# A change to a kernel

A Trainium2 kernel in Tile. Each change is traced through the code before it is run; then its result is given, and at the end why.

## The inputs

From the reference program:

~~~python
D_MODEL = 1024
BATCH = 1
SEQ = 256
DEPTH = 2
GRID_W = 64
CHUNK = 128
EPS = 1e-6
MIX_WIDTH = D_MODEL
RET_HEADS = 8
RET_DH = (MIX_WIDTH // 2) // RET_HEADS
RET_WIDTH = RET_HEADS * RET_DH
ROPE_BASE = 10000.0
NA_HEADS = 8
NA_DH = (MIX_WIDTH // 2) // NA_HEADS
NA_WIDTH = NA_HEADS * NA_DH
NA_WIN_R = 8
NA_WIN_C = 16
NA_QBLK = 16
AB_IN_DIM = 4 * RET_WIDTH + 3 * NA_WIDTH
SSD_INNER = 2 * D_MODEL
SSD_HEADDIM = 64
SSD_HEADS = SSD_INNER // SSD_HEADDIM
SSD_GROUPS = 4
SSD_HPG = SSD_HEADS // SSD_GROUPS
SSD_STATE = 128
SSD_CONV = 5
SSD_XBC = SSD_INNER + 2 * SSD_GROUPS * SSD_STATE
SSD_IN_DIM = SSD_INNER + SSD_XBC + 2 * SSD_HEADS
FFN_DIM = 2816
FFN_CONV = 3
N_EVEN = (DEPTH + 1) // 2
N_ODD = DEPTH // 2
DEPTH_2 = 1
HEAD_DIM = 64
MOBA_HEADS = 8
NSA_HEADS = 8
NSA_GROUPS = 2
NSA_HPG = NSA_HEADS // NSA_GROUPS
N_HEADS_TOTAL = MOBA_HEADS + NSA_HEADS
MOBA_WIDTH = MOBA_HEADS * HEAD_DIM
NSA_WIDTH = NSA_HEADS * HEAD_DIM
NSA_KV_WIDTH = NSA_GROUPS * HEAD_DIM
def setup_inputs(seed=0):
    out = dict(first_inputs(seed))
    for name, value in second_inputs(seed + 1).items():
        if name != "x":
            out[name + "_2"] = value
    return out
def setup_inputs(seed=0):
    import zlib
    import numpy as np
    out = dict(_drawn_inputs(seed))
    spreads = {}
    factors = {'c_conv_b': 3.436,
     'norm_w_2': 5.67,
     'q_norm_a_2': 8.0,
     'k_norm_a_2': 8.0,
     'q_norm_b_2': 8.0,
     'k_norm_cmp_2': 8.0,
     'k_norm_sel_2': 8.0,
     'k_norm_win_2': 8.0,
     'cmp_pos_k_2': 8.0,
     'cmp_w1_k_2': 4.325,
     'cmp_w2_k_2': 4.534,
     'cmp_pos_v_2': 8.0,
     'rel_bias_2': 3.754}
    for name, (base, spread) in spreads.items():
        noise = np.random.default_rng([zlib.crc32(name.encode()), seed]).standard_normal(out[name].shape)
        drawn = base * np.exp(spread * noise) if base else spread * noise
        out[name] = jnp.asarray(drawn.astype(out[name].dtype))
    for name, factor in factors.items():
        out[name] = (out[name] * factor).astype(out[name].dtype)
    return out
~~~

## The kernel

This version passes the check below. Parts that the changes do not touch are left out, as marked.

~~~python
import math
from contextlib import ExitStack
import numpy as np
import concourse.bass as bass
import concourse.tile as tile
from concourse import mybir
from concourse._compat import with_exitstack
import concourse._compat as _compat
def _warn_once_fixed(msg, *args, **kwargs):
    kwargs.pop("level", None)
_compat.warn_once_per_call_stack = _warn_once_fixed
_compat.log.warn_once_per_call_stack = _warn_once_fixed
try:
    import concourse.bass as _b
    _b.log.warn_once_per_call_stack = _warn_once_fixed
except Exception:
    pass
F32 = mybir.dt.float32
F32R = mybir.dt.float32r
BF = mybir.dt.bfloat16
AF = mybir.ActivationFunctionType
OP = mybir.AluOpType
AX = mybir.AxisListType
S = 256
D = 1024
FFN = 2816
EPS = 1e-6
NEG = -1e30
WU = 1072
AH = [200, 700]
TAGS = {"raw": 4, "whi": 5, "wlo": 5, "big": 18, "att": 12, "sq": 2, "xn": 2, "yc": 3, "pj": 3, "qtr": 6,
        "gain": 2, "sm": 16, "st": 12, "cw": 2}
PTAGS = {"acc": 2, "o": 2, "sc": 4}
class Program:
    LOOK = 64
    FUNCS = {"Exp": ("e",), "Tanh": ("e", "s", "g"), "Silu": ("s",), "Gelu_apprx_tanh": ("g",)}
    LAT = {"PE": 200, "DVE": 150, "ACT": 150, "POOL": 150, "DMA": 100}
    LAT_PE = 270
    LAT_SAME = {"PE": 0, "DVE": 130, "ACT": 140, "POOL": 60}
    def __init__(self, tc):
        self.tc, self.nc = tc, tc.nc
        self.ops, self.tiles, self.tags = [], {}, {}
        self.masks = {}
        self.shift, self.ahead = 0, AH[1]
    def pool(self, pool, tag, bufs):
        self.tags[tag] = {"pool": pool, "bufs": bufs, "queue": []}
    def tile(self, tag, shape, dtype, name):
        t = self.tags[tag]["pool"].tile(list(shape), dtype, name=name, tag=tag, bufs=self.tags[tag]["bufs"])
        pitch = 1
        for s in shape[1:]:
            pitch *= s
        self.tiles[t.tensor.name] = {"tag": tag, "pitch": pitch, "w": [], "r": [], "ops": [],
                                     "whole": t.space != bass.MemoryType.SB}
        self.tags[tag]["queue"].append(t.tensor.name)
        return t
    def region(self, ap):
        name = getattr(ap.tensor, "name", None)
        info = self.tiles.get(name)
        if info is None:
            return None
        if info["whole"]:
# ... lines 62 to 65 left out
        mask = self.masks.get(key)
        if mask is None:
            offs, run = [off], 1
            inner = dims[1:]
            if inner and inner[-1][0] == 1:
                run = inner[-1][1]
                inner = inner[:-1]
# ... lines 73 to 80 left out
    def add(self, eng, method, args, kw):
        aps = [a for a in list(args) + list(kw.values()) if isinstance(a, bass.AP)]
        out = kw["out"] if "out" in kw else args[0]
        outs = [out] + ([kw["accum_out"]] if kw.get("accum_out") is not None else [])
        ins = [a for a in aps if not any(a is o for o in outs)]
        if method == "matmul" and not kw.get("start", True):
            ins.append(out)
        i = len(self.ops)
        deps = set()
        reads = [r for r in map(self.region, ins) if r]
        writes = [r for r in map(self.region, outs) if r]
        for n, a, b, m in reads:
            for j, a2, b2, m2 in self.tiles[n]["w"]:
                if a < b2 and a2 < b and m & m2:
                    deps.add(j)
        for n, a, b, m in writes:
            t = self.tiles[n]
            for kind in ("w", "r"):
                keep = []
                for e in t[kind]:
                    j, a2, b2, m2 = e
                    if a < b2 and a2 < b and m & m2:
                        deps.add(j)
                        if a <= a2 and b2 <= b and not m2 & ~m:
                            continue
                    keep.append(e)
                t[kind] = keep
        deps.discard(i)
        names = {r[0] for r in reads + writes}
        for r in reads:
            self.tiles[r[0]]["r"].append((i,) + r[1:])
        for r in writes:
            self.tiles[r[0]]["w"].append((i,) + r[1:])
        for n in names:
            self.tiles[n]["ops"].append(i)
        e, cost, size, busy = self.price(eng, method, out, ins, kw, args)
        func = self.FUNCS.get(str(args[2]).split(".")[-1]) if method == "activation" else None
        self.ops.append({"eng": e, "call": (eng, method, args, kw), "deps": deps, "cost": cost, "size": size,
                         "busy": busy, "func": func, "tiles": names, "key": len(self.ops) + self.shift,
                         "ahead": self.ahead})
    def price(self, eng, method, out, ins, kw, args):
# ... lines 122 to 129 left out
        if eng == "PE":
# ... lines 131 to 135 left out
            return eng, passes * (max(c, out.shape[0] / 1.2) + 2.5), 0, passes * c
        ptr = sum(1 for a in ins if a.shape[-1] == 1 and len(a.shape) == 2 and n > 1)
        big = [a for a in ins if not (a.shape[-1] == 1 and len(a.shape) == 2)]
        psum = any(a.space == bass.MemoryType.PSUM for a in ins)
        if eng == "ACT":
            c = n / 1.2 + (51 if psum else 93) + 93 * ptr
            if kw.get("accum_out") is not None:
                c += 93
        elif eng == "DVE":
            nin = n
            for a in big:
# ... lines 147 to 149 left out
                nin = max(nin, k)
            fast = method in ("tensor_copy", "tensor_scalar", "memset") and not psum and len(big) <= 1
            c = nin / (1.92 if fast else 0.96) + 68 + 61 * (ptr > 0)
            if method == "reciprocal":
# ... lines 154 to 160 left out
    def run(ap):
        n = 1
        for st, k in reversed([tuple(x) for x in (ap.ap if ap.space == bass.MemoryType.DRAM else ap.ap[1:])]):
            if st != n and k > 1:
                break
            n *= k
        return n
# ... lines 168 to 176 left out
        def lat(a, b):
            if a == b:
                return self.LAT_SAME.get(a, 0)
            return self.LAT_PE if b == "PE" and a != "SP" else self.LAT[a]
# ... lines 181 to 198 left out
        def offer(i):
            for n in ops[i]["tiles"]:
                if n in alive:
                    continue
                tag = self.tiles[n]["tag"]
                if tile_pos[n] != tag_next[tag] or not tag_free[tag]:
                    parked[tag].setdefault(n, []).append(i)
                    return
            heapq.heappush(avail[ops[i]["eng"]], (prio[i], i))
        def unpark(tag):
            k = tag_next[tag]
            q = queues[tag]
            if k < len(q) and tag_free[tag] and q[k] in parked[tag]:
                for i in parked[tag].pop(q[k]):
                    offer(i)
        def tile_time(o, t):
            for n in o["tiles"]:
                if n not in alive:
                    f = tag_free[self.tiles[n]["tag"]]
                    t = max(t, min(f) if f else 0)
            return t
# ... lines 220 to 294 left out
    def pe_before(self, i):
        while i and self.ops[i]["eng"] != "PE":
            i -= 1
        return i
    def priority(self):
        return [o["key"] for o in self.ops]
    def emit(self):
        nc = self.nc
        eng = {"PE": nc.tensor, "ACT": nc.scalar, "DVE": nc.vector, "POOL": nc.gpsimd, "SP": nc.sync}
        order = self.schedule()
        with self.tc.manual_schedule():
            for i in order:
                e, method, args, kw = self.ops[i]["call"]
                getattr(eng[e], method)(*args, **kw)
class Engine:
    def __init__(self, prog, name):
        self.prog, self.name = prog, name
    def __getattr__(self, method):
        return lambda *a, **k: self.prog.add(self.name, method, a, k)
@with_exitstack
def build(ctx: ExitStack, tc: tile.TileContext, A: dict, out: bass.AP):
    P = Program(tc)
    PE, ACT, DVE, POOL, SP = (Engine(P, n) for n in ("PE", "ACT", "DVE", "POOL", "SP"))
    SB, PS, DR = bass.MemoryType.SB, bass.MemoryType.PSUM, bass.MemoryType.DRAM
    sbuf = ctx.enter_context(tc.tile_pool(name="sbuf", bufs=1))
    psum = ctx.enter_context(tc.tile_pool(name="psum", bufs=1, space=PS))
    dram = ctx.enter_context(tc.tile_pool(name="dram", bufs=1, space=DR))
# ... lines 322 to 325 left out
    def one(shape, name, dtype=F32, pool=None):
        P.pool(pool or sbuf, name, 1)
        return P.tile(name, shape, dtype, name)
    def big(name, shape=(128, 1024), dtype=F32):
        return P.tile("big", shape, dtype, name)
    def half(name, shape=(128, 512), dtype=F32, tag="att"):
        return P.tile(tag, shape, dtype, name)
    def quarter(name, shape=(128, 256), dtype=F32):
        return P.tile("qtr", shape, dtype, name)
    def small(name, n, p=128, tag="sm"):
        return P.tile(tag, (p, n), F32, name)
    def bank(tag, name):
        return P.tile(tag, (128, 512), F32, name)
    def brow(ap, n):
        return bass.AP(tensor=ap.tensor, offset=ap.offset, ap=[[0, 128], [1, n]])
    xt = [one((128, D), f"xt{i}") for i in range(2)]
    xin = A["x"].rearrange("b (t p) d -> p (b t) d", p=128)
    for tt in range(2):
        SP.dma_start(xt[tt], xin[:, tt])
    ident = one((128, 128), "ident")
    SP.dma_start(ident, A["c_ident"])
    mhalf = one((128, 8), "mhalf")
    DVE.memset(mhalf, -0.5)
    share = [0.0, 0.0]
    def load_w(w, k0, nk, c0, n):
        per = max(1, WU // n)
        parts = []
        for a in range(0, nk, per):
            b = min(nk, a + per)
            sz = (b - a) * n
            raw = P.tile("raw", (128, WU), F32, "raw")[:, :sz]
            SP.dma_start(raw.rearrange("p (k n) -> p k n", n=n),
                         w[(k0 + a) * 128:(k0 + b) * 128, c0:c0 + n].rearrange("(k p) n -> p k n", p=128))
            hv = P.tile("whi", (128, WU), F32R, "whi")[:, :sz]
            lv = P.tile("wlo", (128, WU), F32R, "wlo")[:, :sz]
            ACT.activation(hv, raw, AF.Copy)
            share[0] += share[1]
            (POOL if share[0] >= 1 else DVE).tensor_tensor(lv, raw, hv.bitcast(F32), op=OP.subtract)
# ... lines 364 to 366 left out
            for k in range(b - a):
                parts.append((hv[:, k, :], lv[:, k, :]))
        return parts
    def mm3(ps, sh, sl, mh, ml, start, stop):
        PE.matmul(ps, sh, mh, start=start, stop=False)
        PE.matmul(ps, sh, ml, start=False, stop=False)
        PE.matmul(ps, sl, mh, start=False, stop=stop)
    class Split:
        def __init__(self, name, nk):
            self.h, self.l = [], []
            for k in range(0, nk, 4):
                n = min(4, nk - k)
                self.h.append(big(f"{name}h{k}", (128, n, S), F32R))
                self.l.append(big(f"{name}l{k}", (128, n, S), F32R))
        def __call__(self, k):
            return self.h[k // 4][:, k % 4, :], self.l[k // 4][:, k % 4, :]
        def four(self, k, ts):
            return self.h[k // 4][:, :, ts], self.l[k // 4][:, :, ts]
    def split_to(ps, hl):
        ACT.activation(hl[0], ps, AF.Copy)
        DVE.tensor_tensor(hl[1], ps, hl[0].bitcast(F32), op=OP.subtract)
    def transpose4(src, tag="sc"):
        ps = bank(tag, "tps").rearrange("p (k t) -> p k t", k=4)
        for k in range(4):
            PE.transpose(ps[:, k, :], src[:, k * 128:(k + 1) * 128], ident)
        return ps
    def tsl(tt):
        return slice(tt * 128, (tt + 1) * 128)
    def proj_a(hT, w, c0, n, consumer, k_tiles=8, lead=False):
        ps = [bank("acc", "pa"), bank("acc", "pa")]
        if lead:
            parts = load_w(w, 0, k_tiles, c0, n)
            for tt in range(2):
                for k in range(k_tiles):
                    h, lo = hT(k)
                    mm3(ps[tt][:, :n], h[:, tsl(tt)], lo[:, tsl(tt)], parts[k][0], parts[k][1],
                        k == 0, k == k_tiles - 1)
            for tt in range(2):
                consumer(tt, ps[tt][:, :n])
            return
        hk = k_tiles // 2
        for k0 in (0, hk):
            parts = load_w(w, k0, hk, c0, n)
            if k0 == 0:
                order = [(i, tt) for i in range(hk) for tt in range(2)]
            else:
                order = [(i, tt) for tt in range(2) for i in range(hk)]
            for i, tt in order:
                h, lo = hT(k0 + i)
                mm3(ps[tt][:, :n], h[:, tsl(tt)], lo[:, tsl(tt)], parts[i][0], parts[i][1],
                    k0 + i == 0, k0 + i == k_tiles - 1)
        for tt in range(2):
            consumer(tt, ps[tt][:, :n])
    def proj_b(hT, w, c0, consumer, tag="acc"):
        ps = bank(tag, "pb").rearrange("p (b t) -> p b t", b=2)
        parts = load_w(w, 0, 8, c0, 256)
        for b in range(2):
            cs = slice(b * 128, (b + 1) * 128)
            for k in range(8):
                h, lo = hT(k)
                mm3(ps[:, b, :], parts[k][0][:, cs], parts[k][1][:, cs], h, lo, k == 0, k == 7)
        consumer(ps)
    def rstd_of(ss, n, scale, eps):
        v = small("rv", n)
        DVE.tensor_scalar(v, ss, scale, eps, op0=OP.mult, op1=OP.add)
        return power(v, n)
    def power(v, n, p=128):
        r = small("rs", n, p)
        POOL.tensor_tensor(r, v, mhalf[:p, :n], op=OP.pow)
        return r
    def gain(ap, name):
        g = P.tile("gain", (128, D), F32, name)
        SP.dma_start(g, brow(ap, D))
        return g
    def rstd_model(parts):
        ss, v = small("ss", 2), small("rv", 1)
        for i, p in enumerate(parts):
            sq = half("sq", tag="sq")
            ACT.activation(sq, p, AF.Square, scale=1.0 / 32, accum_out=ss[:, i:i + 1])
        DVE.scalar_tensor_tensor(v, ss[:, 0:1], EPS, ss[:, 1:2], op0=OP.add, op1=OP.add)
        return power(v, 1)
    def halves(t):
        return [t[:, nh * 512:(nh + 1) * 512] for nh in range(2)]
    def prenorm(hT, g, tt):
        r = rstd_model(halves(xt[tt]))
        for nh in range(2):
            xn = half("xn", tag="xn")
            DVE.scalar_tensor_tensor(xn, halves(xt[tt])[nh], r, halves(g)[nh], op0=OP.mult, op1=OP.mult)
            split_to(transpose4(xn), hT.four(nh * 4, tsl(tt)))
    def postnorm(ps, g, tt):
        r = rstd_model(ps)
        for nh in range(2):
            t = half("xn", tag="xn")
            xs = halves(xt[tt])[nh]
            DVE.scalar_tensor_tensor(t, ps[nh], r, halves(g)[nh], op0=OP.mult, op1=OP.mult)
            (POOL if nh == 0 else DVE).tensor_tensor(xs, xs, t, op=OP.add)
    def between(po, gp, gn, name):
        hT = Split(name, 8)
        for tt in range(2):
            if po is not None:
                postnorm(po.ps[tt], gp, tt)
            prenorm(hT, gn, tt)
        return hT
    class OutProj:
        def __init__(self, src, w, n):
            a, b = [bank("acc", "po") for _ in range(2)], [bank("o", "po") for _ in range(2)]
            self.ps = [[a[tt], b[tt]] for tt in range(2)]
            self.src, self.w = src, w
            self.left = {nh: n for nh in range(2)}
            self.begun = set()
        def seg(self, ks, nhs, last=False):
            ws = {nh: load_w(self.w, ks[0], len(ks), nh * 512, 512) for nh in nhs}
            if last:
                order = [(tt, nh, i) for tt in range(2) for nh in nhs for i in range(len(ks))]
            else:
                order = [(tt, nh, i) for nh in nhs for i in range(len(ks)) for tt in range(2)]
            for nh in nhs:
                self.left[nh] -= len(ks)
            for tt, nh, i in order:
                h, lo = self.src(ks[i])
                mm3(self.ps[tt][nh], h[:, tsl(tt)], lo[:, tsl(tt)], ws[nh][i][0], ws[nh][i][1],
                    (tt, nh) not in self.begun, self.left[nh] == 0 and i == len(ks) - 1)
                self.begun.add((tt, nh))
    def softplus_into(dst, x, p, n):
# ... lines 491 to 503 left out
    def layer0():
# ... lines 505 to 518 left out
        def evac_b(dst, scale, i):
            return lambda ps: ACT.activation(dst[:, 2 * i:2 * i + 2, :], ps, AF.Copy, scale=scale)
        proj_a(hT, w, 3072, 512, lambda tt, ps: ACT.activation(nv[:, tt], ps, AF.Copy), lead=True)
        for i in range(2):
            proj_b(hT, w, 2048 + i * 256, evac_b(nqT, 0.125, i))
        for i in range(2):
            proj_b(hT, w, 2560 + i * 256, evac_b(nkT, 1.0, i))
        rpb = A["ab_na_rpb"]
        P.ahead = AH[0]
        skew = [one((64, 7, 128), f"nask{h}", pool=dram) for h in range(8)]
        for h in range(8):
            SP.dma_start(skew[h][:, :, 0:127],
                         bass.AP(tensor=rpb.tensor, offset=rpb.offset + h * 465 + 4 * 31 - 48,
                                 ap=[[0, 64], [31, 7], [1, 127]]))
        P.ahead = AH[1]
        no = [bank("o", "no") for _ in range(2)]
        sums = [small("nsum", 8, tag="st") for _ in range(2)]
        nmx = [small("nmx", 8, tag="st") for _ in range(2)]
        for h in range(8):
            bt = half("nab", (128, 6, 64), tag="yc")
            for qr in range(2):
                SP.dma_start(bt[64 * qr:64 * qr + 64],
                             bass.AP(tensor=skew[h].tensor, offset=skew[h].offset + 63 + (1 - qr) * 128,
                                     ap=[[895, 64], [128, 6], [1, 64]]))
            POOL.tensor_tensor(bt, bt, namask[:, None, :].to_broadcast([128, 6, 64]), op=OP.add)
            b, p0 = h // 2, 64 * (h % 2)
            sp = bank("sc", "ns").rearrange("p (q t) -> p q t", q=2)
            for qt in range(2):
                PE.matmul(sp[:, qt, :], nqT[p0:p0 + 64, b, tsl(qt)], nkT[p0:p0 + 64, b, :], start=True, stop=True)
            s_ = half("nss", (128, 2, S))
            for qt in range(2):
                DVE.tensor_tensor_reduce(s_[:, qt], sp[:, qt],
                                         bt[:, 2 - 2 * qt:6 - 2 * qt, :].rearrange("p r c -> p (r c)"),
                                         -1.0, 3e38, OP.add, OP.min, accum_out=nmx[qt][:, h:h + 1])
            for qt in range(2):
                ACT.activation(s_[:, qt], s_[:, qt], AF.Exp, bias=nmx[qt][:, h:h + 1], scale=-1.0,
                               accum_out=sums[qt][:, h:h + 1])
            tp = bank("sc", "nt").rearrange("p (k q t) -> p k q t", k=2, q=2)
            for qt in range(2):
                for kt in range(2):
                    PE.transpose(tp[:, kt, qt, :], s_[:, qt, tsl(kt)], ident)
            pt = half("npt", (128, 2, 2, 128))
            ACT.activation(pt, tp, AF.Copy)
            for qt in range(2):
                for kt in range(2):
                    PE.matmul(no[qt][:, h * 64:(h + 1) * 64], pt[:, kt, qt, :], nv[:, kt, h * 64:(h + 1) * 64],
                              start=kt == 0, stop=kt == 1)
        for qt in range(2):
            rs = small("nrs", 8)
            DVE.reciprocal(rs, sums[qt])
            on = half("on", (128, 8, 64), tag="yc")
            DVE.tensor_tensor(on, no[qt].rearrange("p (h d) -> p h d", h=8),
                              rs[:, :, None].to_broadcast([128, 8, 64]), op=OP.mult)
            split_to(transpose4(on.rearrange("p h d -> p (h d)")), cat.four(4, tsl(qt)))
        DVE.tensor_scalar(nl, lgt, -1.0, None, op0=OP.mult)
        softplus_into(lg, nl, 128, 16)
        DVE.tensor_scalar(lg, lg, -1.0, None, op0=OP.mult)
        def rot(dst, scale, i):
            def f(ps):
                xs, t2 = half("xs", (128, 2, S), tag="pj"), half("t2", (128, 2, S), tag="pj")
                ACT.activation(xs, ps, AF.Copy, scale=scale)
                for p in range(0, 128, 32):
                    ACT.activation(t2[p ^ 32:(p ^ 32) + 32], ps[p:p + 32], AF.Copy, scale=scale)
                DVE.tensor_tensor(t2, t2, sinT[:, None, :].to_broadcast([128, 2, S]), op=OP.mult)
                DVE.tensor_tensor(xs, xs, cosT[:, None, :].to_broadcast([128, 2, S]), op=OP.mult)
                DVE.tensor_tensor(dst[:, 2 * i:2 * i + 2, :], xs, t2, op=OP.add)
            return f
        for i in range(2):
            proj_b(hT, w, i * 256, rot(qT, 1.0, i))
        for i in range(2):
            proj_b(hT, w, 512 + i * 256, rot(kT, 0.125, i))
        proj_a(hT, w, 1024, 512, lambda tt, ps: ACT.activation(rv[:, tt], ps, AF.Copy))
        yps = [bank("o", "ry") for _ in range(2)]
        for h in range(8):
            ex = half("ex", (128, 384))
# ... lines 594 to 596 left out
            b, p0 = h // 2, 64 * (h % 2)
            sp = bank("sc", "rs").rearrange("p (l t) -> p l t", l=2)
            for i, lt in enumerate((1, 0)):
                PE.matmul(sp[:, i, :], kT[p0:p0 + 64, b, tsl(lt)], qT[p0:p0 + 64, b, :], start=True, stop=True)
            m = half("rm", (128, 2, S))
            exw = bass.AP(tensor=ex.tensor, offset=ex.offset, ap=[list(ex.ap[0]), [128, 2], [1, S]])
            DVE.tensor_tensor(m, sp, exw, op=OP.mult)
            for jt in range(2):
                for i, lt in enumerate((1, 0)):
                    PE.matmul(yps[jt][:, h * 64:(h + 1) * 64], m[:, i, tsl(jt)], rv[:, lt, h * 64:(h + 1) * 64],
                              start=i == 0, stop=i == 1)
        def rg_evac(tt, ps):
            th = half("th", tag="pj")
            ACT.activation(th, ps, AF.Tanh, scale=0.5)
            DVE.scalar_tensor_tensor(gg[:, tt], th, 1.0, ps, op0=OP.add, op1=OP.mult)
            DVE.tensor_tensor(gg[:, tt], gg[:, tt], gn, op=OP.mult)
        proj_a(hT, w, 1536, 512, rg_evac)
        po = OutProj(cat, A["ab_w_out"], 8)
        po.seg([4, 5, 6, 7], [0])
        for jt in range(2):
            y3 = yps[jt].rearrange("p (h d) -> p h d", h=8)
# ... lines 618 to 633 left out
        po.seg([0, 1, 2, 3], [0, 1], last=True)
        return po, gain(A["norm_mix_post"][0:1], "gpost")
    def ffn(l, po, gpo):
        cwb = P.tile("cw", (128, 4, 44), F32, "cwb")
# ... lines 638 to 642 left out
        def conv(ps, blk, name):
            c = quarter(name)
            ACT.activation(c, ps, AF.Identity, bias=cwb[:, 3, blk:blk + 1], scale=cwb[:, 1, blk:blk + 1])
            DVE.scalar_tensor_tensor(c[:, 1:], ps[:, :S - 1], cwb[:, 0, blk:blk + 1], c[:, 1:],
                                     op0=OP.mult, op1=OP.add)
            DVE.scalar_tensor_tensor(c[:, :S - 1], ps[:, 1:], cwb[:, 2, blk:blk + 1], c[:, :S - 1],
                                     op0=OP.mult, op1=OP.add)
            return c
        def gate(i, ps):
            for b in range(2):
                c = conv(ps[:, b], 2 * i + b, f"cg{b}")
                ACT.activation(c, c, AF.Gelu_apprx_tanh)
                gt.append(c)
        def val(i, ps):
            for b in range(2):
                blk = 2 * i + b
                c = conv(ps[:, b], 22 + blk, "cv")
                DVE.tensor_tensor(c, gt.pop(0), c, op=OP.mult)
                split_to(c, u(blk))
        gt = []
        tp = [bank("sc", "gt").rearrange("p (b t) -> p b t", b=2) for _ in range(2)]
        def turn(tt, ps):
            t = half("gtk", tag="att")
            ACT.activation(t, ps, AF.Copy)
            for k in range(4):
                PE.transpose(tp[k // 2][:, k % 2, tsl(tt)], t[:, tsl(k)], ident)
        proj_a(hT, w, 0, 512, turn, lead=True)
# ... lines 670 to 675 left out
        po = OutProj(u, A["ffn_w_down"][l], 22)
        for k in range(0, 18, 2):
            po.seg([k, k + 1], [0, 1])
        po.seg([18, 19, 20, 21], [0, 1], last=True)
        return po, gain(A["norm_ffn_post"][l:l + 1], "gpost")
    def layer1(po, gpo):
# ... lines 682 to 689 left out
        cwb = P.tile("cw", (128, 6, 24), F32, "cwb")
# ... lines 691 to 698 left out
        for gq in range(4):
# ... lines 700 to 702 left out
        xs, zz, yT = {}, {}, {}
        def in_z(gq, lead=False):
            zz[gq] = big(f"zz{gq}", (128, 2, 8, 64))
            zg = zz[gq].rearrange("p t h d -> p t (h d)")
            def fz(tt, ps):
                th = half("th", tag="pj")
                ACT.activation(th, ps, AF.Tanh, scale=0.5)
                DVE.scalar_tensor_tensor(zg[:, tt], th, 1.0, ps, op0=OP.add, op1=OP.mult)
            proj_a(hT, w, gq * 512, 512, fz, lead=lead)
# ... lines 712 to 724 left out
        for tt in range(2):
            tp = bank("sc", "dtp").rearrange("p (a b) -> p a b", b=64)
            for a in range(2):
                PE.transpose(tp[:, a, :], dta[:, a, tsl(tt)], ident[:64, :64])
            ACT.activation(dtt[:, tt], tp[:, 0:2], AF.Copy)
        cps = bank("sc", "cs")
        for dr in range(2):
            for ch in range(2):
# ... lines 733 to 747 left out
        SP.dma_start(prow.rearrange("a h d c t -> (a h) (d c t)"), pv[0:96])
        bps = bank("sc", "bd").rearrange("p (a b) -> p a b", b=32)
        PE.matmul(bps[:, 0, :], tri[:, 0, :], dtt[:, 1, 1, 0:32], start=True, stop=True)
        PE.matmul(bps[:, 1, :], tri[:, 1, :], dtt[:, 0, 1, 32:64], start=True, stop=True)
# ... lines 752 to 757 left out
        def conv5(ps, blk, dst):
            c = quarter("cx")
            ACT.activation(c, ps, AF.Identity, bias=cwb[:, 5, blk:blk + 1], scale=cwb[:, 2, blk:blk + 1])
            for t in (0, 1, 3, 4):
                d_ = t - 2
                o0, o1 = max(0, -d_), S - max(0, d_)
                DVE.scalar_tensor_tensor(c[:, o0:o1], ps[:, o0 + d_:o1 + d_], cwb[:, t, blk:blk + 1],
                                         c[:, o0:o1], op0=OP.mult, op1=OP.add)
            ACT.activation(dst, c, AF.Silu)
        def bc_block(i):
            def f(ps):
                for b in range(2):
                    j = 2 * i + b
                    conv5(ps[:, b], 16 + j, (bT if j < 4 else cT)[:, j % 4])
            return f
        for i in range(4):
            proj_b(hT, w, 4096 + i * 256, bc_block(i), tag=("acc", "sc")[i % 2])
        def in_x(gq):
            xs[gq] = big(f"xs{gq}", (128, 2, 8, 64))
            xg = xs[gq].rearrange("p t h d -> p t (h d)")
            for i in range(2):
                def f(ps):
                    xc = half("xc", (128, 2, S), tag="pj")
                    for b in range(2):
                        conv5(ps[:, b], 4 * gq + 2 * i + b, xc[:, b])
                    tp = bank("sc", "xt").rearrange("p (t b c) -> p t b c", t=2, b=2)
                    for tt in range(2):
                        for b in range(2):
                            PE.transpose(tp[:, tt, b, :], xc[:, b, tsl(tt)], ident)
                    ACT.activation(xg[:, :, i * 256:(i + 1) * 256].rearrange("p t (b c) -> p t b c", b=2), tp, AF.Copy)
                proj_b(hT, w, 2048 + gq * 512 + i * 256, f, tag=("acc", "sc")[i % 2])
        def bc(ap):
            return ap[:, :, None].to_broadcast([128, 8, 64])
        XENG = (POOL, POOL)
        def ssd_group(gq):
            hs = slice(gq * 8, gq * 8 + 8)
            x_, z_ = xs[gq], zz[gq]
            ng = half("ng")
            SP.dma_start(ng, brow(A["c_norm_g"][:, gq * 512:(gq + 1) * 512], 512))
            cbp = bank("sc", "cb").rearrange("p (l t) -> p l t", l=2)
            for lt in range(2):
                PE.matmul(cbp[:, lt, :], bT[:, gq, tsl(lt)], cT[:, gq, :], start=True, stop=True)
            cbm = half("cbm", (128, 2, 2, 128))
            cbo = quarter("cbo", (128, 2, 128))
            for lt in range(2):
                DVE.tensor_tensor(cbm[:, lt], cbp[:, lt, tsl(lt)][:, None, :].to_broadcast([128, 2, 128]),
                                  tri[:, 0:3:2, :], op=OP.mult)
                ACT.activation(cbo[:, lt], cbp[:, lt, tsl(1 - lt)], AF.Copy)
            xto = []
            for tt in range(2):
                t = half(f"xt{tt}", (128, 8, 64))
                POOL.tensor_tensor(t, x_[:, tt], bc(bd[:, 2 + tt, hs]), op=OP.mult)
                xto.append(t)
            yT[gq] = Split(f"yT{gq}", 4)
            for c in range(2):
                mv = big("mv", (99, 2, 8, 128), BF)
                for i in range(2):
                    SP.dma_start(mv[0:96, i], dm[:, gq])
                    SP.dma_start(mv[96:99, i], prow[:, hs, i, c, :])
                xfb = []
                for dr in range(2):
                    t = half(f"x{dr}", (128, 8, 64))
                    XENG[dr].tensor_tensor(t, x_[:, c], bc(dtt[:, c, 0, dr * 32 + gq * 8:dr * 32 + gq * 8 + 8]), op=OP.mult)
                    xfb.append(t)
                yp = bank("o", "sy")
                for q in range(2):
                    es = []
                    for dr in range(2):
                        tps = bank("sc", "tfb")
                        PE.matmul(tps, pst[:, dr, tsl(c)], mv[:, dr, q * 4:q * 4 + 4, :], start=True, stop=True)
                        e = half("e", (128, 4, 128))
                        ef = e.rearrange("p h j -> p (h j)")
                        ACT.activation(ef, tps, AF.Relu, scale=-1.0)
                        ACT.activation(ef, ef, AF.Exp, scale=-1.0)
                        DVE.tensor_tensor(e, e, cbm[:, c, dr][:, None, :].to_broadcast([128, 4, 128]), op=OP.mult)
                        es.append(e)
                    for hh in range(4):
                        h = q * 4 + hh
                        for dr in range(2):
                            PE.matmul(yp[:, h * 64:(h + 1) * 64], es[dr][:, hh], xfb[dr][:, h],
                                      start=dr == 0, stop=dr == 1)
                of = bank("sc", "of")
                PE.matmul(of, cbo[:, 1 - c], xto[1 - c].rearrange("p h d -> p (h d)"), start=True, stop=True)
                t1 = half("t1", (128, 8, 64), tag="yc")
                POOL.tensor_tensor(t1, x_[:, c], bc(dsk[:, hs]), op=OP.mult)
                t2 = half("t2", (128, 8, 64), tag="xn")
                DVE.tensor_tensor(t2, of.rearrange("p (h d) -> p h d", h=8), bc(bd[:, 1 - c, hs]), op=OP.mult)
                DVE.tensor_tensor(t1, t1, t2, op=OP.add)
                DVE.tensor_tensor(t1, yp.rearrange("p (h d) -> p h d", h=8), t1, op=OP.add)
                DVE.tensor_tensor(t1, t1, z_[:, c], op=OP.mult)
                t1f = t1.rearrange("p h d -> p (h d)")
                ss = small("sss", 1)
                sq = half("sq", tag="sq")
                ACT.activation(sq, t1f, AF.Square, accum_out=ss)
                r = rstd_of(ss, 1, 1.0 / 512, 4 * EPS)
                DVE.scalar_tensor_tensor(t1f, t1f, r, ng, op0=OP.mult, op1=OP.mult)
                split_to(transpose4(t1f), yT[gq].four(0, tsl(c)))
        for gq in range(4):
            in_x(gq)
        share[1] = 0.0
        in_z(1)
        ssd_group(0)
        in_z(2)
        ssd_group(1)
        in_z(3)
        ssd_group(2)
        po = OutProj(lambda k: yT[k // 4](k % 4), A["c_w_out"], 16)
        for k in range(0, 12, 4):
            po.seg(list(range(k, k + 4)), [0])
        ssd_group(3)
        for k in range(0, 12, 4):
            po.seg(list(range(k, k + 4)), [1])
        po.seg([12, 13, 14, 15], [0, 1], last=True)
        return po, gain(A["norm_mix_post"][1:2], "gpost")
    def bias_rows():
        rb, oneh, negrow = half("rb", (32, 16)), half("oneh", (32, 384)), half("negr", (16, 384))
        POOL.dma_start(rb, A["rel_bias_2"])
        POOL.dma_start(oneh, A["c_oneh"])
        POOL.dma_start(negrow, A["c_negrow"])
        bp = bank("sc", "bp")
        PE.matmul(bp[:16, :384], rb, oneh, start=True, stop=True)
        br = half("br", (16, 384))
        DVE.tensor_tensor(br, bp[:16, :384], negrow, op=OP.add)
# ... lines 881 to 886 left out
    def block2(bsk, po, gpo):
        w = A["w_in_2"]
        hT = between(po, gpo, gain(A["norm_w_2"], "gpre"), "b")
        k2 = big("k2")
        cut = iter(np.cumsum([0, 6, 4, 64, 128, 128, 8, 60, 48, 64, 256, 16, 16, 128]).tolist())
        a0 = next(cut)
        def piece():
            nonlocal a0
            a1 = next(cut)
            v = k2[:, a0:a1]
            a0 = a1
            return v
# ... lines 899 to 910 left out
        DVE.tensor_scalar(gk[:, 1:4], nrm[:, 3:6], nrm[:, 2:3], 0.125, op0=OP.mult, op1=OP.mult)
        def normT(dst, sc):
            def f(tt, ps):
                p3 = ps.rearrange("p (h d) -> p h d", h=8)
                sq = half("sq", (128, 8, 64), tag="pj")
                ACT.activation(sq, p3, AF.Square)
                s2 = small("hs2", 8)
                DVE.tensor_reduce(s2, sq, axis=AX.X, op=OP.add)
                r = rstd_of(s2, 8, 1.0 / 64, EPS)
                kn = half("kn", (128, 8, 64), tag="pj")
                DVE.tensor_tensor(kn, p3, r[:, :, None].to_broadcast([128, 8, 64]), op=OP.mult)
                tp = transpose4(kn.rearrange("p h d -> p (h d)"))
                ACT.activation(dst[:, :, tsl(tt)], tp, AF.Copy, scale=1.0 if sc is None else sc)
            return f
        def attn(q, kfun, vfun, bias0, name):
            o = [bank("o", name) for _ in range(2)]
            sums = [small(f"asum{t}", 8, tag="st") for t in range(2)]
            nmx = [small(f"amx{t}", 8, tag="st") for t in range(2)]
            for h in range(8):
                b, p0 = h // 2, 64 * (h % 2)
                bt = quarter("bias")
                SP.dma_start(bt, bass.AP(tensor=bsk.tensor, offset=bsk.offset + (bias0 + h) * 128 * 384 + 127,
                                         ap=[[383, 128], [1, S]]))
                sp = bank("sc", "as")
                kk = kfun(h)
                PE.matmul(sp[:, 0:128], q[p0:p0 + 64, b, 0:128], kk[:, 0:128], start=True, stop=True)
                PE.matmul(sp[:, 128:384], q[p0:p0 + 64, b, 128:256], kk, start=True, stop=True)
                s_ = half("ass", (128, 384))
                cols = (slice(0, 128), slice(128, 384))
                for qt in range(2):
                    DVE.tensor_tensor_reduce(s_[:, cols[qt]], sp[:, cols[qt]], bt[:, 128 * (1 - qt):], -1.0, 3e38,
                                             OP.add, OP.min, accum_out=nmx[qt][:, h:h + 1])
                for qt in range(2):
                    ACT.activation(s_[:, cols[qt]], s_[:, cols[qt]], AF.Exp, bias=nmx[qt][:, h:h + 1], scale=-1.0,
                                   accum_out=sums[qt][:, h:h + 1])
                tp = bank("sc", "at")
                for i in range(3):
                    PE.transpose(tp[:, tsl(i)], s_[:, tsl(i)], ident)
                pt = half("apt", (128, 384))
                ACT.activation(pt, tp[:, :384], AF.Copy)
                hs = slice(h * 64, (h + 1) * 64)
                PE.matmul(o[0][:, hs], pt[:, 0:128], vfun(0, h), start=True, stop=True)
                PE.matmul(o[1][:, hs], pt[:, 128:256], vfun(0, h), start=True, stop=False)
                PE.matmul(o[1][:, hs], pt[:, 256:384], vfun(1, h), start=False, stop=True)
            return o, sums
        qa, ka = big("qa", (128, 4, S)), big("ka", (128, 4, S))
        va = big("va", (128, 2, 512))
        proj_a(hT, w, 0, 512, normT(qa, None), lead=True)
        proj_a(hT, w, 512, 512, normT(ka, gk[:, 0:1]))
        proj_a(hT, w, 1024, 512, lambda tt, ps: ACT.activation(va[:, tt], ps, AF.Copy))
        ksw = big("ksw", (128, 2, 2, S))
        vv = big("vv")
        vsw = vv[:, 0:512].rearrange("p (t s d) -> p t s d", t=2, s=2)
        vbd = vv[:, 512:1024].rearrange("p (h d) -> p h d", h=8)
        qb = big("qb", (128, 4, S))
        def swkv(tt, ps):
            p4 = ps.rearrange("p (s v g d) -> p s v g d", s=2, v=2, g=2)
# ... lines 968 to 973 left out
            kn = half("kn", (128, 2, 2, 2, 64), tag="pj")
            for s_ in range(2):
                DVE.tensor_tensor(kn[:, s_], kp[:, s_][:, :, None, :].to_broadcast([128, 2, 2, 64]),
                                  r[:, 2 * s_:2 * s_ + 2][:, :, None, None].to_broadcast([128, 2, 2, 64]), op=OP.mult)
            ACT.activation(vsw[:, tt].rearrange("p s (g d) -> p s g d", g=2), p4[:, :, 1], AF.Copy)
            tp = transpose4(kn.rearrange("p s g c d -> p (s g c d)")).rearrange("p (s g) t -> p s g t", s=2)
            for s_ in range(2):
                ACT.activation(ksw[:, s_, :, tsl(tt)], tp[:, s_], AF.Copy, scale=gk[:, 2 + s_:3 + s_])
        oa, asums = attn(qa, lambda h: ka[64 * (h % 2):64 * (h % 2) + 64, h // 2, :],
                         lambda kt, h: va[:, kt, h * 64:(h + 1) * 64], 0, "oa")
        proj_a(hT, w, 2816, 512, swkv)
        proj_a(hT, w, 2048, 512, normT(qb, None))
        ya = big("ya", (128, 2, 512))
        for tt in range(2):
# ... lines 988 to 992 left out
        def kcvc(ps):
            for par in range(2):
                for gq in range(2):
                    gs = slice(64 * gq, 64 * gq + 64)
                    src = ps[gs, :, par:]
                    src = bass.AP(tensor=src.tensor, offset=src.offset, ap=[list(src.ap[0]), [S, 2], [2, 16], [16, 15]])
                    DVE.tensor_tensor(st[64 * par:64 * par + 64, :, :, gq * 15:(gq + 1) * 15], src,
                                      pos[gs, par, :, :, None].to_broadcast([64, 2, 16, 15]), op=OP.add)
        proj_b(hT, w, 2560, kcvc)
        for kv in range(2):
            w1 = A["cmp_w1_k_2" if kv == 0 else "cmp_w1_v_2"]
            cb_ = bank("sc", "ch")
            hp, hq, cp, t2 = cb_[:, 0:S], cb_[:, 256:316].rearrange("p (i c) -> p i c", i=2), cb_[:, 320:384], cb_[:, 384:448]
            for part in range(4):
                raw = P.tile("raw", (128, WU), F32, "raw")[:, :1024].rearrange("p (k n) -> p k n", k=4)
                SP.dma_start(raw, w1[part * 512:(part + 1) * 512].rearrange("(k p) n -> p k n", p=128))
                for k in range(4):
                    s_ = part * 4 + k
                    PE.matmul(hp[:30, :S], st[:, kv, s_, :], raw[:, k, :], start=s_ == 0, stop=s_ == 15)
            h1 = quarter("h1", (30, S))
# ... lines 1013 to 1042 left out
        def zgate(dst, ps, lo, n):
            th = half("th", tag="pj")
            ACT.activation(th[:, :n], ps, AF.Tanh, scale=0.5)
            DVE.scalar_tensor_tensor(dst[:, lo:lo + n], th[:, :n], 1.0, ps, op0=OP.add, op1=OP.mult)
        def gb0(tt, ps):
            ACT.activation(gb[:, tt].rearrange("p h c -> p (h c)"), ps[:, :24], AF.Tanh, scale=0.5)
            zgate(zb[:, tt], ps[:, 24:268], 0, 244)
# ... lines 1050 to 1052 left out
        def coef(tt, br_, sm):
            rs = small("crs", 8)
            DVE.reciprocal(rs, sm)
            DVE.scalar_tensor_tensor(rs, gb[:, tt, :, br_], 1.0, rs, op0=OP.add, op1=OP.mult)
            DVE.tensor_scalar(rs, rs, 0.5, None, op0=OP.mult)
            return rs[:, :, None].to_broadcast([128, 8, 64])
        def swa(s_):
            return attn(qb, lambda h: ksw[64 * (h % 2):64 * (h % 2) + 64, s_, h // 4, :],
                        lambda kt, h: vsw[:, kt, s_, (h // 4) * 64:(h // 4) * 64 + 64], 8, f"os{s_}")
        def swa_out(s_, o, sm):
            for tt in range(2):
                o3 = o[tt].rearrange("p (h d) -> p h d", h=8)
                if s_ == 0:
                    DVE.tensor_tensor(ob[:, tt], o3, coef(tt, 1, sm[tt]), op=OP.mult)
                else:
                    t = half("ot", (128, 8, 64), tag="yc")
                    DVE.tensor_tensor(t, o3, coef(tt, 2, sm[tt]), op=OP.mult)
                    DVE.tensor_tensor(ob[:, tt], ob[:, tt], t, op=OP.add)
# ... lines 1071 to 1104 left out
        for tt in range(2):
# ... lines 1106 to 1113 left out
            def fa(tt, ps):
                t = mg[tt] = half("mga")
                DVE.scalar_tensor_tensor(t, gms[0, nh][:, tt], 1.0, ps, op0=OP.add, op1=OP.mult)
            def fb(tt, ps):
                t = half("mgb", tag="yc")
                DVE.scalar_tensor_tensor(t, gms[1, nh][:, tt], 1.0, ps, op0=OP.add, op1=OP.mult)
                DVE.tensor_tensor(t, t, mg[tt], op=OP.add)
                split_to(transpose4(t), mT.four(nh * 4, tsl(tt)))
            proj_a(yaT, A["w_branch_a_2"], nh * 512, 512, fa, k_tiles=4)
            proj_a(ybT, A["w_branch_b_2"], nh * 512, 512, fb, k_tiles=4)
        po = OutProj(mT, A["w_out_2"], 8)
        for k in (0, 2, 4):
            po.seg([k, k + 1], [0, 1])
        po.seg([6, 7], [0, 1], last=True)
        ov = out.rearrange("b (t p) d -> p (b t) d", p=128)
        for tt in range(2):
# ... lines 1130 to 1145 left out
    half = 32
# ... lines 1147 to 1189 left out
def _arrange(inputs):
# ... lines 1191 to 1210 left out
    o["nrm6"] = np.tile(np.stack([a[n][0] for n in names], axis=1), (2, 1))
    pos = np.stack([a["cmp_pos_k_2"][0], a["cmp_pos_v_2"][0]])
    o["cmp_pos"] = np.tile(pos.reshape(2, 16, 2, 64).transpose(3, 2, 0, 1), (2, 1, 1, 1))
# ... lines 1214 to 1217 left out
def kernel(**inputs):
# ... lines 1219 to 1223 left out
    for name, a in _arrange(inputs).items():
        arrays[f"in_{name}"] = a
        aps[name] = nc.dram_tensor(f"in_{name}", a.shape, mybir.dt.from_np(a.dtype), kind="ExternalInput").ap()
    out = nc.dram_tensor("out_0_dram", (1, S, D), F32, kind="ExternalOutput").ap()
# ... lines 1228 to 1232 left out
~~~

## The check

Each version is built for the chip and then run in the instruction-level simulator with its race detector on. The run must end, and the outputs must be finite and agree with the reference within bounds. A version can fail by a data race, a semaphore race, a deadlock, NaN or inf, wrong values, a read of memory that it has not written, or a refusal by the build. The simulator fills memory that was never written with NaN and refuses most reads of bytes that still belong to an earlier tile. Tile gives a tile its slot at its first write; tiles of one tag take their slots in the order in which the code first writes them, while other ready work may be reordered; a deadlock over slots is found when the kernel is built. The race detector takes semaphore waits and drains, with what follows from them, as order. Queue order serves between TensorE's matmuls and transposes, except in the row-tile case below; on another engine it does not order a compute instruction's write after an earlier compute instruction's read, whatever the distance. It also counts as data races, when nothing orders them, two engines on one PSUM bank and 32-partition quadrant, reads included; two matmuls from different row tiles of one tiling mode into one bank and quadrant; and two Pool instructions in which different Q7 cores both read or both write the same 16 partitions, the cores being counted from each operand's start partition. A wait on an engine's compute instruction covers its earlier compute instructions. Most reads of SBUF or PSUM bytes last written under another tensor's name are refused, padding included.

## Change 1, to the kernel above

~~~diff
--- before.py
+++ after.py
@@ -28,6 +28,7 @@
 NEG = -1e30
 WU = 1072
 AH = [200, 700]
+DEPTH = [1, 1, 1, 1]
 TAGS = {"raw": 4, "whi": 5, "wlo": 5, "big": 18, "att": 12, "sq": 2, "xn": 2, "yc": 3, "pj": 3, "qtr": 6,
         "gain": 2, "sm": 16, "st": 12, "cw": 2}
 PTAGS = {"acc": 2, "o": 2, "sc": 4}
@@ -392,6 +393,12 @@
         return ps
     def tsl(tt):
         return slice(tt * 128, (tt + 1) * 128)
+    def staged(first, second, n, depth):
+        for i in range(n + depth):
+            if i < n:
+                first(i)
+            if i >= depth:
+                second(i - depth)
     def proj_a(hT, w, c0, n, consumer, k_tiles=8, lead=False):
         ps = [bank("acc", "pa"), bank("acc", "pa")]
         if lead:
@@ -534,7 +541,8 @@
         no = [bank("o", "no") for _ in range(2)]
         sums = [small("nsum", 8, tag="st") for _ in range(2)]
         nmx = [small("nmx", 8, tag="st") for _ in range(2)]
-        for h in range(8):
+        ns = {}
+        def na_score(h):
             bt = half("nab", (128, 6, 64), tag="yc")
             for qr in range(2):
                 SP.dma_start(bt[64 * qr:64 * qr + 64],
@@ -545,7 +553,7 @@
             sp = bank("sc", "ns").rearrange("p (q t) -> p q t", q=2)
             for qt in range(2):
                 PE.matmul(sp[:, qt, :], nqT[p0:p0 + 64, b, tsl(qt)], nkT[p0:p0 + 64, b, :], start=True, stop=True)
-            s_ = half("nss", (128, 2, S))
+            s_ = ns[h] = half("nss", (128, 2, S))
             for qt in range(2):
                 DVE.tensor_tensor_reduce(s_[:, qt], sp[:, qt],
                                          bt[:, 2 - 2 * qt:6 - 2 * qt, :].rearrange("p r c -> p (r c)"),
@@ -553,6 +561,8 @@
             for qt in range(2):
                 ACT.activation(s_[:, qt], s_[:, qt], AF.Exp, bias=nmx[qt][:, h:h + 1], scale=-1.0,
                                accum_out=sums[qt][:, h:h + 1])
+        def na_sum(h):
+            s_ = ns.pop(h)
             tp = bank("sc", "nt").rearrange("p (k q t) -> p k q t", k=2, q=2)
             for qt in range(2):
                 for kt in range(2):
@@ -563,6 +573,7 @@
                 for kt in range(2):
                     PE.matmul(no[qt][:, h * 64:(h + 1) * 64], pt[:, kt, qt, :], nv[:, kt, h * 64:(h + 1) * 64],
                               start=kt == 0, stop=kt == 1)
+        staged(na_score, na_sum, 8, DEPTH[0])
         for qt in range(2):
             rs = small("nrs", 8)
             DVE.reciprocal(rs, sums[qt])
@@ -772,19 +783,27 @@
             return f
         for i in range(4):
             proj_b(hT, w, 4096 + i * 256, bc_block(i), tag=("acc", "sc")[i % 2])
+        waiting = []
+        def late(depth, f=None):
+            if f is not None:
+                waiting.append(f)
+            while len(waiting) > depth:
+                waiting.pop(0)()
         def in_x(gq):
             xs[gq] = big(f"xs{gq}", (128, 2, 8, 64))
             xg = xs[gq].rearrange("p t h d -> p t (h d)")
+            def turn(i, xc):
+                tp = bank("sc", "xt").rearrange("p (t b c) -> p t b c", t=2, b=2)
+                for tt in range(2):
+                    for b in range(2):
+                        PE.transpose(tp[:, tt, b, :], xc[:, b, tsl(tt)], ident)
+                ACT.activation(xg[:, :, i * 256:(i + 1) * 256].rearrange("p t (b c) -> p t b c", b=2), tp, AF.Copy)
             for i in range(2):
-                def f(ps):
+                def f(ps, i=i):
                     xc = half("xc", (128, 2, S), tag="pj")
                     for b in range(2):
                         conv5(ps[:, b], 4 * gq + 2 * i + b, xc[:, b])
-                    tp = bank("sc", "xt").rearrange("p (t b c) -> p t b c", t=2, b=2)
-                    for tt in range(2):
-                        for b in range(2):
-                            PE.transpose(tp[:, tt, b, :], xc[:, b, tsl(tt)], ident)
-                    ACT.activation(xg[:, :, i * 256:(i + 1) * 256].rearrange("p t (b c) -> p t b c", b=2), tp, AF.Copy)
+                    late(DEPTH[3], lambda: turn(i, xc))
                 proj_b(hT, w, 2048 + gq * 512 + i * 256, f, tag=("acc", "sc")[i % 2])
         def bc(ap):
             return ap[:, :, None].to_broadcast([128, 8, 64])
@@ -809,7 +828,7 @@
                 POOL.tensor_tensor(t, x_[:, tt], bc(bd[:, 2 + tt, hs]), op=OP.mult)
                 xto.append(t)
             yT[gq] = Split(f"yT{gq}", 4)
-            for c in range(2):
+            def head(c):
                 mv = big("mv", (99, 2, 8, 128), BF)
                 for i in range(2):
                     SP.dma_start(mv[0:96, i], dm[:, gq])
@@ -844,6 +863,9 @@
                 DVE.tensor_tensor(t2, of.rearrange("p (h d) -> p h d", h=8), bc(bd[:, 1 - c, hs]), op=OP.mult)
                 DVE.tensor_tensor(t1, t1, t2, op=OP.add)
                 DVE.tensor_tensor(t1, yp.rearrange("p (h d) -> p h d", h=8), t1, op=OP.add)
+                t1s[c] = t1
+            def tail(c):
+                t1 = t1s.pop(c)
                 DVE.tensor_tensor(t1, t1, z_[:, c], op=OP.mult)
                 t1f = t1.rearrange("p h d -> p (h d)")
                 ss = small("sss", 1)
@@ -852,8 +874,13 @@
                 r = rstd_of(ss, 1, 1.0 / 512, 4 * EPS)
                 DVE.scalar_tensor_tensor(t1f, t1f, r, ng, op0=OP.mult, op1=OP.mult)
                 split_to(transpose4(t1f), yT[gq].four(0, tsl(c)))
+            t1s = {}
+            for c in range(2):
+                head(c)
+                late(DEPTH[2], lambda c=c: tail(c))
         for gq in range(4):
             in_x(gq)
+        late(0)
         share[1] = 0.0
         in_z(1)
         ssd_group(0)
@@ -865,6 +892,7 @@
         for k in range(0, 12, 4):
             po.seg(list(range(k, k + 4)), [0])
         ssd_group(3)
+        late(0)
         for k in range(0, 12, 4):
             po.seg(list(range(k, k + 4)), [1])
         po.seg([12, 13, 14, 15], [0, 1], last=True)
@@ -926,7 +954,8 @@
             o = [bank("o", name) for _ in range(2)]
             sums = [small(f"asum{t}", 8, tag="st") for t in range(2)]
             nmx = [small(f"amx{t}", 8, tag="st") for t in range(2)]
-            for h in range(8):
+            ss = {}
+            def score(h):
                 b, p0 = h // 2, 64 * (h % 2)
                 bt = quarter("bias")
                 SP.dma_start(bt, bass.AP(tensor=bsk.tensor, offset=bsk.offset + (bias0 + h) * 128 * 384 + 127,
@@ -935,7 +964,7 @@
                 kk = kfun(h)
                 PE.matmul(sp[:, 0:128], q[p0:p0 + 64, b, 0:128], kk[:, 0:128], start=True, stop=True)
                 PE.matmul(sp[:, 128:384], q[p0:p0 + 64, b, 128:256], kk, start=True, stop=True)
-                s_ = half("ass", (128, 384))
+                s_ = ss[h] = half("ass", (128, 384))
                 cols = (slice(0, 128), slice(128, 384))
                 for qt in range(2):
                     DVE.tensor_tensor_reduce(s_[:, cols[qt]], sp[:, cols[qt]], bt[:, 128 * (1 - qt):], -1.0, 3e38,
@@ -943,6 +972,8 @@
                 for qt in range(2):
                     ACT.activation(s_[:, cols[qt]], s_[:, cols[qt]], AF.Exp, bias=nmx[qt][:, h:h + 1], scale=-1.0,
                                    accum_out=sums[qt][:, h:h + 1])
+            def wsum(h):
+                s_ = ss.pop(h)
                 tp = bank("sc", "at")
                 for i in range(3):
                     PE.transpose(tp[:, tsl(i)], s_[:, tsl(i)], ident)
@@ -952,6 +983,7 @@
                 PE.matmul(o[0][:, hs], pt[:, 0:128], vfun(0, h), start=True, stop=True)
                 PE.matmul(o[1][:, hs], pt[:, 128:256], vfun(0, h), start=True, stop=False)
                 PE.matmul(o[1][:, hs], pt[:, 256:384], vfun(1, h), start=False, stop=True)
+            staged(score, wsum, 8, DEPTH[1])
             return o, sums
         qa, ka = big("qa", (128, 4, S)), big("ka", (128, 4, S))
         va = big("va", (128, 2, 512))
~~~

### Trace

1. The hunks in order.
 - `DEPTH = [1, 1, 1, 1]` is a new module list.
 - `staged` is a new helper that runs `first(i)`, then `second(i - depth)`.
 - Layer 0 neighbourhood attention: the head loop splits into `na_score` and `na_sum`, with `ns[h]` carrying `s_` (tag "att"). Banks used are "sc" and "o".
 - `late` and `waiting`: a queue shared by all of layer 1.
 - `in_x`: the transposes move into `turn(i, xc)`, which is queued. Tags touched are "pj", "sc" and "big" (`xs`).
 - `ssd_group`: the loop body splits into `head(c)` and a queued `tail(c)`. Tags touched are "yc", "sq", "sm", "sc", "att" (`ng`) and "big" (`yT`, `zz`).
 - `late(0)` is added after the `in_x` loop and after `ssd_group(3)`.
 - `attn`: split into `score` and `wsum`, with `ss[h]` carrying `s_`.

2. `staged` with n = 8, depth 1. Trip 0 runs first(0). Trip 1 runs first(1), second(0). Trip 4 runs first(4), second(3). Trip 8 runs only second(7). Every head is scored once and summed once, and `ns.pop(h)` always finds a key stored one trip earlier.

3. Slots for `na_score`/`na_sum`. Do the live tiles exceed the tags? `bt` ("yc", 3) ends inside `na_score`, at the `tensor_tensor_reduce`. In "att" (12) the peak is `nss` of h, `nss` of h+1 and one `npt`, so 3 from this loop. "sc" (4): `sp` ends at the reduce and `tp` at the copy, so one is needed at a time. The banks `no[qt]` see their groups complete per head: start at kt 0, stop at kt 1, with nothing from another head between, since `na_score` writes only an "sc" bank. `sums` columns are all written before `DVE.reciprocal(rs, sums[qt])`, because that comes after `staged` returns. This place closes.

4. `attn` has the same shape. `quarter("bias")` ends inside `score`, and two `ass` plus one `apt` fit in "att". The start=False matmul into `o[1]` directly follows its start=True partner in `wsum`. `kfun` and `vfun` are arguments, so the closures read the right operands. `attn` returns after trip 8, so `sums` and `o` are complete. No fault.

5. `in_x`: does `lambda: turn(i, xc)` bind late? `i` is a default argument of `f(ps, i=i)` and `xc` is local to that call of `f`, so each lambda holds its own pair. `turn` and `xg` belong to one call of `in_x`. Across the 8 blocks, block 0 queues. Block 1 writes `xc`, then runs turn of block 0. Block 7 runs turn of block 6. `late(0)` runs the last one before `in_z(1)`. Live "pj" tiles: 2 of 3. The `ps` bank has its last read in `conv5`, before the popped `turn` asks for an "sc" bank. Are all `xs` columns written before `ssd_group(0)`? Yes, `late(0)` stands between. Closed.

6. `ssd_group` closures: `t1s = {}` is bound before the first `head(0)`, `c=c` is bound early, and `z_`, `ng`, `gq` are per call. In the queue, with depth 1:
 - group 0: `head(0)`, queue [t00]; `head(1)`, queue [t00, t01], t00 runs. Left: [t01].
 - group 1: `head(0)`, t01 runs; `head(1)`, t10 runs. Left: [t11].
 - group 2: `head(0)`, t11 runs; `head(1)`, t20 runs. Left: [t21].
 - group 3: `head(0)`, t21 runs; `head(1)`, t30 runs. `late(0)` runs t31.
 So the second tail of each group is added to the program inside the next group.

7. Slots for the longer lives. "yc": the pending `t1` plus the current one, 2 of 3. "att" at group g+1 `head(0)`: old `ng`, new `ng`, `cbm`, two `xt`, two `xfb`, two `e`, 9 of 12. "big" at group 1 `head(0)`, from the printed tiles: `hT` 4 at most, `zz0`–`zz2` 3, `xs1`–`xs3` 3, `yT` 2 (`yT[1]` is not yet written), `mv` 1, 13 of 18. The homes of `bT`, `cT` are in left-out lines, so the total cannot be formed exactly. No shortage follows from the printed lines.

8. Who reads `yT`, and when? `split_to(transpose4(t1f), yT[gq].four(0, tsl(c)))` is the only printed writer, and it now stands in `tail`. The reader is `OutProj(lambda k: yT[k // 4](k % 4), ...)`. The code order at the end is `ssd_group(2)`, then `po.seg(list(range(k, k + 4)), [0])` for k = 0, 4, 8, then `ssd_group(3)`. Trips k = 0 and k = 4 read `yT[0]` and `yT[1]`: t01 and t11 have already run (step 6), so both column halves are written.

9. Trip k = 8: `ks = [8, 9, 10, 11]`, `k // 4 = 2`, so `h, lo` come from `yT[2]`. The order (not last) is `(nh, i, tt)` with tt = 0 and 1, and `mm3` uses `h[:, tsl(tt)]`. For tt = 0 the columns 0:128 were written by t20. For tt = 1 the columns 128:256 are written only by t21. Does any call flush t21 before this seg? The `late(0)` calls stand after the `in_x` loop and after `ssd_group(3)`; `OutProj` and `seg` never call `late`. So t21 is still in `waiting`.

10. Can the scheduler mend this? In `add`, a read takes dependencies from `self.tiles[n]["w"]`, the writes already added. For `yT[2]` that holds only t20's region, columns 0:128 of each k. `m & m2` for the other columns is empty (the mask lines are partly left out, but the columns are disjoint), and in any case t21 has no op yet. When t21 is added later, `for kind in ("w", "r")` makes its write depend on those reads. The reads therefore precede the write on every schedule that respects the dependencies.

11. What do the matmuls read? `yT[2]` has its slot from t20's first write, but the second halves of both tiles have never been written under that name. The bytes are either those of an earlier "big" tile, whose read is refused, or unwritten NaN. Twelve matmuls (4 k, 3 products) at tt = 1 do so, sh or sl being the bad operand.

12. The rest: segs with `[1]` and the last seg come after `late(0)`, so they read complete tiles.

13. Weighing: steps 2 to 7 give no failure. Step 9 is certain and step 10 shows that no schedule avoids it. A slot deadlock at build would be met earlier, but no printed count supports one. If the slot's bytes happened to be fresh, the same read would be of memory that it has not written. The forecast is a read of `yT[2]`'s columns 128:256 that were never written under that tile.

Verdict before the run: it reads memory that it has not written, or goes out of bounds (chance of passing: 3 in 100).

### Result

The version read memory that it had not written, or went out of bounds.

~~~text
RuntimeError: Attempt to read data for sbuf tensor yT2h0_1027 (id: 807) accessed memory that's potentially conflicting with
  - sh0_670 (line 49, id: 519)
~~~

## Trying a fix

Step 9 found this: `yT2h0_1027` (id 807) is the high half of `yT[2]`, read before group 2's last tail is added; the bytes last belonged to `sh0_670` (line 49, id 519). A flush is needed before the seg with k = 8; placed there, it still leaves two segs ahead of the tail.

~~~diff
--- before.py
+++ after.py
@@ -891,4 +891,6 @@
         po = OutProj(lambda k: yT[k // 4](k % 4), A["c_w_out"], 16)
         for k in range(0, 12, 4):
+            if k == 8:
+                late(0)
             po.seg(list(range(k, k + 4)), [0])
         ssd_group(3)
~~~

The pending tail now writes columns 128:256 of `yT[2]` before the program adds their reads, so `add` records the dependency. Group 3 starts with an empty queue and the existing `late(0)` flushes its last tail. The tail takes one "sc" bank and no "big" tile, and it frees `zz2` and `ng` earlier, so slot pressure should not grow. The staged attention of block 2, which the stopped run may not have reached, is the remaining risk. Chance of passing: 91 in 100.

The patched version passed the check.

The pass confirms that the read of `yT[2]` now follows its writes; the patched version was not run on a chip. The patch cures the fault. It gives up placing group 2's last tail behind `head(0)` of group 3, but every other tail keeps the place that the change gave it among the heads. By the code (not run), the reads of `yT` come after their writes for `DEPTH[2]` up to 2: at 3, t11 would still be queued when the seg with k = 4 reads `yT[1]`.

## Why change 1 failed

The deciding rule, from the code of `add` and the message: a read gets order only from writes added earlier, and most reads of bytes last written under another tensor's name are refused. In the kernel before the change, both `split_to` calls ran inside the `c` loop, before `ssd_group(2)` returned.

By the code a chip would also multiply stale bytes (not run).

The trace in hindsight. Steps 8 to 10 decided it: the reader of `yT[2]`, the tail still queued, and the dependency that points the wrong way. They hold. Step 11 left open refused bytes or NaN; the result settles that the bytes belonged to an earlier tile. Step 7's "big" total and the mask in step 10 rested partly on left-out lines; the patched version passes with the depth unchanged and all tails but one deferred as before, so no slot deadlock arose at the build.

To carry over. When a change defers a producer through a queue like `late`, replay the queue to each consumer and check that the consumer's code stands after the pop that writes every column it reads. A tracer that derives order from earlier writes cannot supply a write added later.
